# A change to a kernel

A Trainium2 kernel in raw Bass. Each change is traced through the code before it is run; then its result is given, and at the end why.

## The inputs

From the reference program:

~~~python
D_MODEL = 1024
BATCH = 1
SEQ = 512
DEPTH = 1
CHUNK = 64
D_CONV = 1024
CONV_WIDTH = 3
HEAD_DIM = 64
N_HEADS = 16
D_ATT = N_HEADS * HEAD_DIM
Q_BLOCK = 128
N_GROUPS = 4
EXPERTS_PER_GROUP = 8
N_EXPERTS = N_GROUPS * EXPERTS_PER_GROUP
TOP_K = 2
D_EXPERT = 512
MOE_BLOCK = 256
EPS = 1e-6
SPLITS = (D_CONV, D_CONV, D_CONV, D_ATT, D_ATT, D_ATT, N_HEADS, D_MODEL, D_MODEL)
D_IN_PROJ = sum(SPLITS)
DEPTH_2 = 2
RMS_EPS = 1e-6
M_HEADS = 4
M_HEAD_DIM = D_MODEL // 4
M_WIDTH = M_HEADS * M_HEAD_DIM
CONV_K = 4
P_GROUPS = 4
P_WINDOWS = (2, 4, 8, 16)
P_GROUP_DIM = D_MODEL // 4
P_WIDTH = P_GROUPS * P_GROUP_DIM
A_IN = 3 * M_WIDTH + 2 * M_HEADS + 2 * P_WIDTH
A_OUT_IN = M_WIDTH + P_WIDTH
C_HEADS = 8
QK_NOPE = 128
QK_ROPE = 64
QK_HEAD = QK_NOPE + QK_ROPE
V_HEAD = 128
Q_LORA = 384
KV_LORA = 256
C_WIDTH = C_HEADS * V_HEAD
C_IN = Q_LORA + KV_LORA + QK_ROPE + C_WIDTH
ROPE_THETA = 10000.0
N_A = (DEPTH_2 + 1) // 2
N_C = DEPTH_2 // 2
_drawn_inputs = setup_inputs
def setup_inputs(seed=0):
    out = dict(first_inputs(seed))
    for name, value in second_inputs(seed + 1).items():
        if name != "x":
            out[name + "_2"] = value
    return out
def setup_inputs(seed=0):
    import zlib
    import numpy as np
    out = dict(_drawn_inputs(seed))
    spreads = {}
    factors = {'conv_b': 3.604,
     'a_norm_g_2': 2.745,
     'a_conv_b_2': 4.515,
     'a_head_norm_g_2': 7.774,
     'a_skip_2': 8.0,
     'c_norm_g_2': 8.0,
     'c_q_norm_g_2': 8.0,
     'c_kv_norm_g_2': 8.0,
     'c_qn_g_2': 8.0,
     'c_kn_g_2': 8.0}
    for name, (base, spread) in spreads.items():
        noise = np.random.default_rng([zlib.crc32(name.encode()), seed]).standard_normal(out[name].shape)
        drawn = base * np.exp(spread * noise) if base else spread * noise
        out[name] = __import__('jax').numpy.asarray(drawn.astype(out[name].dtype))
    for name, factor in factors.items():
        out[name] = (out[name] * factor).astype(out[name].dtype)
    return out
~~~

## The kernel

This version passes the check below. Parts that the changes do not touch are left out, as marked.

~~~python
from contextlib import ExitStack
import numpy as np
import concourse.bass as bass
from concourse import mybir
F32 = mybir.dt.float32
F32R = mybir.dt.float32r
BF16 = mybir.dt.bfloat16
I32 = mybir.dt.int32
ALU = mybir.AluOpType
ACT = mybir.ActivationFunctionType
AX_X = mybir.AxisListType.X
P = 128
SEQ = 512
D = 1024
# ... lines 15 to 22 left out
FC = FE // P
# ... lines 24 to 43 left out
BASE = 16512
SLICE = 8192
RINGS = 3
BIG = 16384
# ... lines 48 to 88 left out
    n, steps, before = H1 * TT, [], ("qk", 0)
    after = {("qk", j): ("qk", j + 1) if j == 6 else ("gatt", j // 2) if j % 2 else ("v1", (j + 1) // 2) for j in range(1, 7)}
# ... lines 91 to 127 left out
def outputs_in_order():
# ... lines 129 to 139 left out
    o += [("h2T", 1, TT - 1), ("logits", 0), ("ranks", 0), ("table", 0), ("table", 1)]
# ... lines 141 to 167 left out
def banks_of(order):
    beside = {key for _, _, done, _, _, _ in head_steps() for key in done}
    used, place, turn, dense = [0] * 8, {}, 0, 0
    for key in order:
# ... lines 172 to 189 left out
        elif key[0] == "logits":
# ... lines 191 to 200 left out
def build_kernel(nc, t):
    with ExitStack() as ctx:
# ... lines 203 to 211 left out
        turned = ctx.enter_context(nc.psum_tensor("turned", [P, 1024], F32))
        bank = [turned[:, 512 * (i // 3):512 * (i // 3) + 512] if i in (0, 3)
                else ctx.enter_context(nc.psum_tensor(f"bank{i}", [P, 512], F32)) for i in range(8)]
# ... lines 215 to 284 left out
        ring_down = [big("down0", 7, shape=(P, FC, D)), big("down1", 2, shape=(P, FC, D))]
        gate_lo = [big("gate_lo0", 4, F32R), big("gate_lo1", 0, F32R)]
        up_lo = [big("up_lo0", 5, F32R), big("up_lo1", 1, F32R)]
        down_lo = [big("down_lo0", 7, F32R, (P, FC, D)), big("down_lo1", 2, F32R, (P, FC, D))]
        gate_hi = big("gate_hi", 3, F32R)
        up_hi = at("up_hi", [P, KC, FE], F32R, BASE)
        down_hi = at("down_hi", [P, FC, D], F32R, BASE + BIG)
# ... lines 292 to 473 left out
        for (name, *ix), n in ((k, n) for k, n in slice_no.items()):
# ... lines 475 to 480 left out
            if (name, *ix) in half_turn:
                last_of[n] = ("half", half_turn[(name, *ix)])
# ... lines 483 to 486 left out
        def bank_of(key):
            return bank[place_of[key][0]]
        def open_bank(pe, key):
# ... lines 490 to 492 left out
            return bank[b]
        def until_made(eng, key):
            eng.wait_ge(results, order[key] + 1)
            return bank_of(key)
# ... lines 497 to 529 left out
        gathered = sem("gathered")
        scattered = sem("scattered")
        x_turned, gate_done, up_done, down_done, sums_done = (sem(n) for n in ("x_turned", "gate_done", "up_done", "down_done", "sums_done"))
        gate_hi_made, up_hi_made, down_hi_made = sem("gate_hi_made"), sem("up_hi_made"), sem("down_hi_made")
        gate_lo_made, up_lo_made, down_lo_made = sem("gate_lo_made"), sem("up_lo_made"), sem("down_lo_made")
        x_hi_made, x_lo_made, gate_out, up_out = sem("x_hi_made"), sem("x_lo_made"), sem("gate_out"), sem("up_out")
# ... lines 536 to 555 left out
        def _(sp):
            def load_slice(n):
                src, _, _ = slices[n]
                if n >= RINGS and n not in range(slices1, slices1 + RINGS):
                    key = last_of[n - RINGS]
                    if key[0] == "half":
                        sp.wait_ge(sem("half_used"), key[1])
                    else:
                        sp.wait_ge(results, order[key] + 1)
                if isinstance(src, tuple):
                    for b, part in enumerate(src):
                        sp.dma_start(ring_view(raw, n)[:, :, b * P:(b + 1) * P], part).then_inc(w_landed[n % RINGS], 16)
                else:
                    sp.dma_start(ring_view(raw, n), src).then_inc(w_landed[n % RINGS], 16)
            def load_expert(e, p):
                sp.dma_start(ring_gate[p][:, :, :], gate_src(e)).then_inc(gate_landed[p], 16)
                sp.dma_start(ring_up[p][:, :, :], up_src(e)).then_inc(up_landed[p], 16)
                sp.dma_start(ring_down[p][:, :, :], down_src(e)).then_inc(down_landed[p], 16)
            gate_src = lambda e: t["w_e_gate"][bass.ds(e, 1)].rearrange("e (p c) n -> p (e c) n", p=P)
            up_src = lambda e: t["w_e_up"][bass.ds(e, 1)].rearrange("e (p c) n -> p (e c) n", p=P)
            down_src = lambda e: t["w_e_down"][bass.ds(e, 1)].rearrange("e (c p) n -> p (e c) n", p=P)
            def next_gate(e, p):
                sp.wait_ge(gate_done, each(e, 1, 1))
                sp.dma_start(ring_gate[p][:, :, :], gate_src(each(e, 1, 2))).then_inc(gate_landed[p], 16)
            def next_up(e, p):
                sp.wait_ge(up_done, each(e, 1, 1))
                sp.dma_start(ring_up[p][:, :, :], up_src(each(e, 1, 2))).then_inc(up_landed[p], 16)
            def next_down(e, p):
                sp.wait_ge(down_done, each(e, 1, 1))
                sp.dma_start(ring_down[p][:, :, :], down_src(each(e, 1, 2))).then_inc(down_landed[p], 16)
            for tt in range(TT):
                sp.dma_start(x_tok[:, tt, :], x_v[:, tt, :]).then_inc(x_loaded[tt], 16)
            for n in range(slices1):
                if n == slice_no[("conv_out", 0)]:
                    g0 = VECS.index("norm_ffn_g") * KC
                    sp.dma_start(gain_dram.rearrange("(c p) o -> p c o", p=P), t["vecs"][:, g0:g0 + KC].unsqueeze(2),
                                 allow_slow_non_contiguous=True).then_inc(sem("gain_row_made"), 16)
                if n == slice_no[("mix_out", 0, 0)]:
                    until_taken(sp, ("OT1", KC - 1))
                    sp.dma_start(x1_tok[:, :, :], x_v).then_inc(x_back, 16)
                    sp.wait_ge(sem("gain_row_made"), 16)
                    sp.dma_start(g_ffn[:, :], gain_dram.rearrange("d o -> o d").to_broadcast([P, D])).then_inc(sem("g_ffn_loaded"), 16)
                load_slice(n)
            sp.dma_start(w_router[:, :, :], t["w_router"]).then_inc(router_loaded, 16)
            until_taken(sp, ("att_out", KC - 1))
            load_expert(0, 0)
            sp.wait_ge(results, order[("mix_out", 1, TT - 1)] + 1)
            sp.dma_start(ring_down[1][:, :, :], down_src(1)).then_inc(down_landed[1], 16)
            for tt in range(TT):
                sp.wait_ge(sem("h2_rows"), tt + 1)
                sp.dma_start(h2_dram[tt * P:(tt + 1) * P, :], h2g[:, tt, :]).then_inc(h2_stored, 16)
# ... lines 607 to 613 stand in the diff
            next_gate((None, 0), 0)
            next_up((None, 0), 0)
            with sp.Fori(0, NE // 2 - 2) as i:
                for k in range(2):
                    e, p = (i, 1 + k), (1 + k) % 2
                    next_gate(e, p)
                    next_up(e, p)
                    next_down(expert(e, -1), 1 - p)
            next_gate((None, NE - 3), 1)
            next_up((None, NE - 3), 1)
            next_down((None, NE - 4), 0)
            sp.wait_ge(gate_done, NE - 1)
            sp.dma_start(down_last[:, :, :], down_src(NE - 1)).then_inc(sem("last_down_landed"), 16)
            sp.wait_ge(up_done, NE)
            load_slice(slices1)
            load_slice(slices1 + 1)
            sp.wait_ge(down_done, NE - 1)
            load_slice(slices1 + 2)
            count, expert_of = over_values(sp)
            with sp.If(count > 0):
                with sp.Fori(0, OVF) as i:
                    with sp.If(count > i):
                        sp.wait_ge(sem("ovf_free"), i + 1)
                        e = expert_of(i)
                        sp.dma_start(ring_gate[0][:, :, :], gate_src(e)).then_inc(sem("ovf_gate"), 16)
                        sp.dma_start(ring_up[0][:, :, :], up_src(e)).then_inc(sem("ovf_up"), 16)
                        sp.dma_start(ring_down[0][:, :, :], down_src(e)).then_inc(sem("ovf_down"), 16)
            sp.wait_ge(moe_done, 1)
            y_v = y_dram[0:TOPK * SEQ, :].rearrange("(k t p) d -> k p t d", k=TOPK, p=P)
            for tt in TILES2:
                sp.dma_start(y1_tok[:, tt, :], y_v[0, :, tt, :]).then_inc(sem(f"y1_loaded{tt}"), 16)
                sp.dma_start(y2_tok[:, tt, :], y_v[1, :, tt, :]).then_inc(sem(f"y2_loaded{tt}"), 16)
            for tt in range(TT):
                sp.wait_ge(sem("x3_made"), tt + 1)
                sp.dma_start(x3_dram[tt * P:(tt + 1) * P, :], x1_tok[:, tt, :]).then_inc(x3_stored, 16)
            first3 = slice_no[("w_out2", 0, 0)]
            for n in range(slices1 + RINGS, n_slices):
                load_slice(n)
                if n == first3:
                    until_taken(sp, ("zp", KC - 1))
                    sp.wait_ge(x3_stored, 16 * TT)
                    sp.dma_start(x4_tok[:, :, :], tok_view(x3_dram)).then_inc(sem("x3_back"), 16)
# ... lines 656 to 664 left out
        def _(pool):
# ... lines 666 to 684 left out
            pool.wait_ge(results, order[("logits", 0)] + 1)
            def gather():
                pool.indirect_dma_start(out=xg[:, :], out_offset=None, in_=h2_dram,
                                        in_offset=bass.IndirectOffsetOnAxis(ap=get_row[:, :], axis=0),
                                        bounds_check=SEQ - 1, oob_is_err=False).then_inc(gathered, 16)
# ... lines 690 to 730 left out
            pool.wait_ge(gathered, 16 * (NE // 2 + 1))
# ... lines 732 to 782 left out
        def _(act):
# ... lines 784 to 891 left out
            for i, _, done, now, pt, _ in plan:
                for key, q in now:
                    split_piece(slice_no[key], q)
                if i is not None:
# ... lines 896 to 901 left out
                    took(nc.scalar.activation(p_t[i % 4][:, 0:keys], bank_of(("S1", i))[:, 0:keys], ACT.Exp,
# ... lines 903 to 920 left out
            def attention(n_items, S, PT, O, p_buf, pT_buf, bias_made, scale, among):
                for step_ in range(n_items + LAG):
# ... lines 923 to 930 left out
                    if 0 <= i < n_items:
# ... lines 932 to 938 left out
                        took(nc.scalar.activation(p_buf[i % 4][:, 0:keys], bank_of((S, i))[:, 0:keys], ACT.Exp,
# ... lines 940 to 972 left out
            def gate_high(e, p, half):
                if half == 0:
                    act.wait_ge(gate_done, each(e, 1))
                    act.wait_ge(gate_landed[p], each((e[0], e[1] - p), 8, 16))
                cs = slice(half * KC // 2, min(half * KC // 2 + KC // 2, SPLIT_KC))
                copy(gate_hi[:, cs, :], ring_gate[p][:, cs, :]).then_inc(gate_hi_made, 1)
            def up_high(e, p):
                act.wait_ge(up_done, each(e, 1))
                act.wait_ge(up_landed[p], each((e[0], e[1] - p), 8, 16))
                for half in range(2):
                    cs = slice(half * KC // 2, min(half * KC // 2 + KC // 2, SPLIT_KC))
                    copy(up_hi[:, cs, :], ring_up[p][:, cs, :]).then_inc(up_hi_made, 1)
            def down_high(e, p):
                act.wait_ge(down_done, each(e, 1))
                act.wait_ge(down_landed[p], each((e[0], e[1] - p), 8, 16))
                for half in range(2):
                    cs = slice(half * FC // 2, (half + 1) * FC // 2)
                    copy(down_hi[:, cs, :], ring_down[p][:, cs, :]).then_inc(down_hi_made, 1)
            def x_high(e, p):
                if p == 0:
                    act.wait_ge(x_turned, e[1] // 2 + 1 if e[0] is None else e[0] + (e[1] // 2 + 1))
                copy(xs[p][:, :, 0:CAP], turned_of(p)).then_inc(x_hi_made, 1)
            def silu(e):
                act.wait_ge(sums_done, each(e, 1, 1))
                nc.scalar.activation(sg[:, :, :], bank[1][:, 0:FC * CAP].rearrange("p (f c) -> p f c", f=FC), ACT.Silu)\
                    .then_inc(silu_made, 1)
            def hx_high(e):
                act.wait_ge(gated_made, each(e, 1, 1))
                copy(hxs[:, :, 0:CAP], hx[:, :, :]).then_inc(hx_hi_made, 1)
            def gate_copy(e):
                act.wait_ge(gate_done, each(e, 1, 1))
                copy(g_sb[:, :], bank[2][:, :]).then_inc(gate_out, 1)
            def up_copy(e):
                act.wait_ge(up_done, each(e, 1, 1))
                copy(u_sb[:, :], bank[4][:, :]).then_inc(up_out, 1)
            def y_lows(e):
                act.wait_ge(down_done, each(e, 1, 1))
                copy(y_low[:, 0:512], bank[6][CAP:2 * CAP, :])
                copy(y_low[:, 512:1024], bank[7][CAP:2 * CAP, :]).then_inc(y_low_made, 1)
            def period(e, p):
                silu(expert(e, -1))
                gate_high(expert(e, 1), 1 - p, 0)
                hx_high(expert(e, -1))
                gate_copy(e)
                x_high(expert(e, 1), 1 - p)
                gate_high(expert(e, 1), 1 - p, 1)
                up_copy(e)
                up_high(expert(e, 1), 1 - p)
                y_lows(expert(e, -1))
                down_high(e, p)
            gate_high((None, 0), 0, 0)
            gate_high((None, 0), 0, 1)
            up_high((None, 0), 0)
            down_high((None, 0), 0)
            for b in range(8):
# ... lines 1028 to 1036 stand in the diff
            with act.Fori(0, NE // 2 - 1) as i:
                for k in range(2):
                    period((i, 1 + k), (1 + k) % 2)
            last = (None, NE - 1)
            silu(expert(last, -1))
            gate_copy(last)
            act.wait_ge(gate_done, NE)
            act.wait_ge(sem("last_down_landed"), 16)
            for half in range(2):
                cs = slice(half * FC // 2, (half + 1) * FC // 2)
                copy(down_hi_last[:, cs, :], down_last[:, cs, :]).then_inc(down_hi_made, 1)
                if half == 0:
                    up_copy(last)
                    hx_high(expert(last, -1))
            silu(last)
            act.wait_ge(gated_made, NE)
            copy(hxs_last[:, :, 0:CAP], hx[:, :, :]).then_inc(hx_hi_made, 1)
            y_lows(expert(last, -1))
            split(slices1, n_slices)
            act.wait_ge(down_done, NE)
            act.wait_ge(y_made, NE - 1)
            copy(y_low[:, 0:512], bank[3][CAP:2 * CAP, :])
            copy(y_low[:, 512:1024], bank[5][CAP:2 * CAP, :]).then_inc(y_low_made, 1)
            count, _ = over_values(act)
            with act.If(count > 0):
                with act.Fori(0, OVF) as i:
                    with act.If(count > i):
                        act.wait_ge(sem("ovf_gate_made"), i + 1)
                        nc.scalar.activation(sg[:, :, :], bank[2][:, 0:FC * CAP].rearrange("p (f c) -> p f c", f=FC),
                                             ACT.Silu).then_inc(sem("ovf_silu"), 1)
                        act.wait_ge(sem("ovf_y_made"), i + 1)
                        copy(ys[0][:, 0:512], bank[6][0:CAP, :])
                        copy(ys[0][:, 512:1024], bank[7][0:CAP, :]).then_inc(sem("ovf_ys"), 1)
            step(nc.scalar.activation(mark[:, 3:4], const[:, C_ONE:C_ONE + 1], ACT.Sqrt))
            act.wait_ge(moe_done, 1)
            made = 0
            for tt in TILES2:
                made += 1
                act.wait_ge(sem("x2_made"), made)
                if tt == TILE_ON_PE:
                    squares(x2_psum[:, :], junk2[:, :], tt)
                else:
                    squares(x1_tok[:, tt, :], junk2[:, :], tt)
# ... lines 1080 to 1319 left out
        def _(pe):
# ... lines 1321 to 1351 left out
            def token_wide(name, n, cols, terms, ready=None, before={}, after=None, tile_ready=None, between={}):
                banks = [bank_of((name, n, tt)) for tt in range(TT)]
# ... lines 1354 to 1392 left out
            def idle_turns(out, n):
                for _ in range(n):
                    pe.transpose(out[:, 0:P], ident, ident)
# ... lines 1396 to 1424 left out
            idle_turns(bank[7], 27)
# ... lines 1426 to 1436 left out
            def dense_group(key, g):
                wh, wl = weights(slice_no[slice_of(key)]) if g == 0 else (ring_view(r, slice_no[slice_of(key)]) for r in (w_hi, w_lo))
                out = open_bank(pe, key) if g == 0 else bank_of(key)
# ... lines 1440 to 1492 left out
            def logits_of(tt):
                for h in range(2):
                    until_taken(pe, ("h2T", h, tt))
                out = open_bank(pe, ("logits", 0)) if tt == 0 else bank_of(("logits", 0))
                for c in range(KC):
                    ins = pe.matmul(out[:, tt * 36:(tt + 1) * 36], h2T[:, tt, c, :], w_router[:, c, :], start=c == 0, stop=c == KC - 1)
                return ins
            def after_mix(tt):
                if tt >= 1:
                    turn_x1(1, tt - 1)
                if tt == 2:
                    pe.wait_ge(sem("router_scaled"), 1)
                if tt >= 2:
                    logits_of(tt - 2)
            def turn_first():
                for tt in range(TT):
                    turn_x1(0, tt)
            mix_terms = [(mixT_hi, mixT_lo, 0), (mixT_hi, mixT_lo, 4)]
            token_wide("mix_out", 0, 512, mix_terms, chunk_taken("att_out"))
            token_wide("mix_out", 1, 512, mix_terms, before={1: turn_first}, after=after_mix)
            turn_x1(1, TT - 1)
            logits_of(TT - 2)
            logits_of(TT - 1).then_inc(results, 1)
            pe.wait_ge(sem("hots_made"), 1)
            out = open_bank(pe, ("ranks", 0))
            for tt in range(TT):
                for b in range(tt + 1):
                    pe.matmul(out[:, tt * NE:(tt + 1) * NE], up_b[:, :] if b == tt else ones_b[:, :],
                              hots[:, b, :, :].rearrange("p g e -> p (g e)"), start=b == 0, stop=b == tt)
            for b in range(TT):
                ins = pe.matmul(out[:, TT * NE:(TT + 1) * NE], ones_b[:, :], hots[:, b, :, :].rearrange("p g e -> p (g e)"),
                                start=b == 0, stop=b == TT - 1)
            ins.then_inc(results, 1)
            pe.wait_ge(sem("slots_made"), 1)
            out = open_bank(pe, ("table", 0))
            for q in range(TOPK * TT):
                ins = pe.matmul(out[0:CAP, 0:NE], hot_slot[:, q, :], hot_block[:, q, 0:NE], start=q == 0, stop=q == TOPK * TT - 1)
            ins.then_inc(results, 1)
            until_taken(pe, ("logits", 0))
            idle_turns(bank_of(("logits", 0)), 26)
            pe.wait_ge(sem("slots_made"), 2)
            out = open_bank(pe, ("table", 1))
# ... lines 1535 to 1540 stand in the diff
                rows = xg[:, :].rearrange("t (p c) -> t c p", c=KC)
                return pe.transpose(turned[:, c * P:(c + 1) * P], rows[:, c, :], ident)
            def turn_rows(done):
                rows = xg[0:CAP, :].rearrange("t (p c) -> t c p", c=KC)
                for c in range(KC):
                    ins = pe.transpose(bank[0][:, c * CAP:(c + 1) * CAP], rows[:, c, :], ident[0:CAP, 0:CAP])
                ins.then_inc(done, 1)
            def up_product(out, w, x, done):
                for f in range(FC):
                    for c in range(KC):
                        ins = pe.matmul(out[:, f * CAP:(f + 1) * CAP], w[:, c, f * P:(f + 1) * P], x[:, c, :],
                                        start=c == 0, stop=c == KC - 1)
                ins.then_inc(done, 1)
            def down_product(w, x, done):
                for a in range(2):
                    for f in range(FC):
                        ins = pe.matmul(bank[6 + a][0:CAP, :], x[:, f, :], w[:, f, a * 512:(a + 1) * 512],
                                        start=f == 0, stop=f == FC - 1)
                ins.then_inc(done, 1)
            def row_product(out, x, wh, wl, w, c, e, low_made):
                if c % (KC // 2) == 0:
                    pe.wait_ge(low_made, each(e, 2, 1 + c // (KC // 2)))
                if c >= SPLIT_KC:
                    return pe.matmul(out[:, :], x[:, c, :].bitcast(F32), w[:, c, :], start=False, stop=c == KC - 1)
                pe.matmul(out[:, :], x[:, c, :], wh[:, c, :], start=c == 0, stop=False)
                return pe.matmul(out[:, :], x[:, c, :], wl[:, c, :], start=False, stop=c == KC - 1)
            def both_halves(out, x, wh, wl, w, e, low_made, done):
                for c in range(KC):
                    ins = row_product(out, x, wh, wl, w, c, e, low_made)
                ins.then_inc(done, 1)
            def gate_waits(e, p):
                pe.wait_ge(gate_out, each(e, 1))
                pe.wait_ge(x_lo_made, each(e, 1, 1))
            def gate_product(e, p):
                gate_waits(e, p)
                both_halves(bank[2], xs[p], gate_hi, gate_lo[p], ring_gate[p], e, gate_lo_made, gate_done)
            def sum_waits(e):
                pe.wait_ge(gate_out, each(e, 1, 1))
                pe.wait_ge(up_out, each(e, 1, 1))
                pe.wait_ge(gated_made, each(e, 1))
            def sum_of(k):
                src, f = (g_sb, u_sb)[k // FC], k % FC
                return pe.matmul(bank[1][:, k * CAP:(k + 1) * CAP], src[:, f * P:(f + 1) * P], twice[:, :], start=True, stop=True)
# ... lines 1584 to 1588 left out
            def turn_waits(e):
                pe.wait_ge(x_lo_made, each(e, 1))
                pe.sem_inc(turn, 1)
                pe.wait_ge(gathered, each(e, 8, 16))
                pe.sem_inc(turn, 1)
            def gate_among(e, p, turn_next):
                gate_waits(e, p)
                for c in range(KC):
                    ins = row_product(bank[2], xs[p], gate_hi, gate_lo[p], ring_gate[p], c, e, gate_lo_made)
                    if c == KC - 1:
                        ins.then_inc(gate_done, 1)
                    if c == 1:
                        sum_waits(expert(e, -1))
                        if turn_next:
                            turn_waits(expert(e, 1))
                    if c % 2 == 1:
                        for k in (c - 1, c):
                            ins = sum_of(k)
                            if k == KC - 1:
                                ins.then_inc(sums_done, 1)
                        if turn_next:
                            for k in (c - 1, c):
                                ins = turn_pair(k)
                                if k == KC - 1:
                                    ins.then_inc(x_turned, 1)
            def down_both(e, p):
                pe.wait_ge(hx_lo_made, each(e, 1, 1))
                pe.wait_ge(y_made, each(e, 1))
                for f in range(FC):
                    if f % (FC // 2) == 0:
                        pe.wait_ge(down_lo_made, each(e, 2, 1 + f // (FC // 2)))
                    for w in (down_hi, down_lo[p]):
                        for a in range(2):
                            ins = pe.matmul(bank[6 + a][:, :], hxs[:, f, :], w[:, f, a * 512:(a + 1) * 512],
                                            start=f == 0 and w is down_hi, stop=f == FC - 1 and w is not down_hi)
                ins.then_inc(down_done, 1)
            def up_both(e, p):
                both_halves(bank[4], xs[p], up_hi, up_lo[p], ring_up[p], e, up_lo_made, up_done)
            def period(e, p):
                gate_among(e, p, turn_next=p == 1)
                up_both(e, p)
                down_both(expert(e, -1), 1 - p)
            pe.wait_ge(sem("routed"), 1)
            pe.wait_ge(gathered, 16)
# ... lines 1633 to 1638 stand in the diff
                for k in range(2):
                    period((i, 1 + k), (1 + k) % 2)
            last = (None, NE - 1)
            gate_among(last, 1, turn_next=False)
            up_both(last, 1)
            sums(last)
            down_both(expert(last, -1), 0)
            pe.wait_ge(hx_lo_made, NE)
            for f in range(FC):
                if f % (FC // 2) == 0:
                    pe.wait_ge(down_lo_made, 2 * (NE - 1) + 1 + f // (FC // 2))
                for w in (down_hi_last, down_lo_last):
                    for a in range(2):
                        ins = pe.matmul(bank[(3, 5)[a]][:, :], hxs_last[:, f, :], w[:, f, a * 512:(a + 1) * 512],
                                        start=f == 0 and w is down_hi_last, stop=f == FC - 1 and w is not down_hi_last)
            ins.then_inc(down_done, 1)
            count, _ = over_values(pe)
            with pe.If(count > 0):
                with pe.Fori(0, OVF) as i:
                    with pe.If(count > i):
                        pe.wait_ge(sem("ovf_x"), i * 16 + 16)
                        pe.sem_inc(turn, 1)
                        turn_rows(sem("ovf_turned"))
                        pe.wait_ge(sem("ovf_xt"), i + 1)
                        pe.wait_ge(sem("ovf_gate"), i * 16 + 16)
                        up_product(bank[2], ring_gate[0], xT, sem("ovf_gate_made"))
                        pe.wait_ge(sem("ovf_up"), i * 16 + 16)
                        up_product(bank[4], ring_up[0], xT, sem("ovf_up_made"))
                        pe.wait_ge(sem("ovf_hx"), i + 1)
                        pe.wait_ge(sem("ovf_down"), i * 16 + 16)
                        down_product(ring_down[0], hx, sem("ovf_y_made"))
            pe.wait_ge(moe_done, 1)
            idle_turns(bank[6], 22)
            for a in range(2):
                pe.matmul(bank[3 * a][:, :], ident, x1_tok[:, TILE_ON_PE, a * 512:(a + 1) * 512], start=True, stop=False)
            pe.wait_ge(sem("w_diag_made"), TOPK)
            pe.wait_ge(sem(f"y1_loaded{TILE_ON_PE}"), 16)
            for a in range(2):
                pe.matmul(bank[3 * a][:, :], w_diag[:, 0, :], y1_tok[:, TILE_ON_PE, a * 512:(a + 1) * 512], start=False, stop=False)
            pe.wait_ge(sem(f"y2_loaded{TILE_ON_PE}"), 16)
            for a in range(2):
                ins = pe.matmul(bank[3 * a][:, :], w_diag[:, 1, :], y2_tok[:, TILE_ON_PE, a * 512:(a + 1) * 512], start=False, stop=True)
            ins.then_inc(sem("x2_summed"), 1)
            pe.wait_ge(sem("x2_made"), 2 * TT - 2)
            idle_turns(bank[6], 24)
# ... lines 1684 to 1844 left out
        def _(dve):
# ... lines 1846 to 2090 left out
            src = until_made(dve, ("logits", 0))
            took(V.tensor_tensor(lg[:, :, :], src[:, 0:TT * 36].rearrange("p (t n) -> p t n", t=TT),
                                 rstd[:, 0:TT].unsqueeze(2).to_broadcast([P, TT, 36]), ALU.mult), ("logits", 0))
            until_taken(dve, ("logits", 0))
# ... lines 2095 to 2104 left out
                step(V.tensor_reduce(low, cand_, AX_X, ALU.min))
                step(V.tensor_tensor(one, over_t(back[:, 0:n], n), on_row(low, n), ALU.is_equal))
            g_top, low, g_val, top1, top2, dif, e2, den = (sm[:, k, 0:4] for k in range(8))
            step(V.tensor_reduce(g_top, lg_g, AX_X, ALU.max))
            first_of(lg_g, g_top, NG, cand_g[:, :, :], one_g[:, :, :], low)
            V.tensor_tensor(cand_g[:, :, :], lg_g, on_row(g_top, NG), ALU.subtract).then_inc(sem("router_e1"), 1)
            step(V.tensor_tensor(wide[:, :, :, :], lg_e, one_g[:, :, :].unsqueeze(3).to_broadcast([P, TT, NG, EPG]), ALU.mult))
            step(V.tensor_reduce(les[:, :, :], wide[:, :, :, :].rearrange("p t g e -> p t e g"), AX_X, ALU.add))
            step(V.tensor_reduce(top1, les[:, :, :], AX_X, ALU.max))
            first_of(les[:, :, :], top1, EPG, cand[:, :, :], one1[:, :, :], low)
            step(V.scalar_tensor_tensor(out=les2[:, :, :], in0=one1[:, :, :], scalar=MASKED, in1=les[:, :, :],
                                        op0=ALU.mult, op1=ALU.add))
            step(V.tensor_reduce(top2, les2[:, :, :], AX_X, ALU.max))
            first_of(les2[:, :, :], top2, EPG, cand[:, :, :], one2[:, :, :], low)
            for k, one in enumerate((one1, one2)):
                ins = V.tensor_tensor(hot[:, k, :, :, :], one[:, :, :].unsqueeze(2).to_broadcast([P, TT, NG, EPG]),
                                      one_g[:, :, :].unsqueeze(3).to_broadcast([P, TT, NG, EPG]), ALU.mult)
            step(ins)
            V.tensor_tensor(hots[:, :, :, :], hot[:, 0, :, :, :], hot[:, 1, :, :, :], ALU.add).then_inc(sem("hots_made"), 1)
            V.tensor_tensor(dif, top2, top1, ALU.subtract).then_inc(sem("router_e3"), 1)
            dve.wait_ge(sem("router_e2"), 1)
            step(V.memset(ones_e[:, :], 1.0))
            step(V.tensor_reduce(g_val, eg[:, :, :], AX_X, ALU.add))
            step(V.reciprocal(g_val, g_val))
            src = until_made(dve, ("ranks", 0))
            of_expert = hot[:, :, :, :, :].rearrange("p k t g e -> p k t (g e)")
            wide2 = hot_slot[:, :, 0:NE].rearrange("p (k t) e -> p k t e", k=TOPK)
            V.tensor_scalar(counts[:, 8:], src[:, TT * NE:(TT + 1) * NE], -1.0, None, ALU.add)
            step(V.tensor_tensor(wide2, of_expert, src[:, 0:TT * NE].rearrange("p (t e) -> p t e", t=TT).unsqueeze(1)
                                 .to_broadcast([P, TOPK, TT, NE]), ALU.mult))
            step(V.tensor_reduce(counts[:, 0:8], hot_slot[:, :, 0:NE], AX_X, ALU.add))
            step(V.tensor_scalar(blocks[:, :], counts[:, :], 1.0 / CAP, 0.5 / CAP - 0.5, ALU.mult, ALU.add))
            step(V.tensor_scalar(blocks[:, :], blocks[:, :], ROUNDER, None, ALU.add))
            took(V.tensor_scalar(blocks[:, :], blocks[:, :], -ROUNDER, None, ALU.add), ("ranks", 0))
            until_taken(dve, ("ranks", 0))
            def low_half(lo, raw_, hi, e, half, hi_made_, lo_made_):
                n = hi.shape[1] // 2
                cs = slice(half * n, min(half * n + n, SPLIT_KC))
                dve.wait_ge(hi_made_, each(e, 2, 1 + half))
                V.tensor_tensor(lo[:, cs, :], raw_[:, cs, :], hi[:, cs, :].bitcast(F32), ALU.subtract).then_inc(lo_made_, 1)
            def gate_low_half(e, p, half):
                low_half(gate_lo[p], ring_gate[p], gate_hi, e, half, gate_hi_made, gate_lo_made)
# ... lines 2147 to 2152 stand in the diff
            def down_low(e, p):
                for half in range(2):
                    low_half(down_lo[p], ring_down[p], down_hi, e, half, down_hi_made, down_lo_made)
            def x_low(e, p):
                dve.wait_ge(x_hi_made, each(e, 1, 1))
                V.tensor_tensor(xs[p][:, :, CAP:], turned_of(p),
                                xs[p][:, :, 0:CAP].bitcast(F32), ALU.subtract).then_inc(x_lo_made, 1)
            def gated(e):
                dve.wait_ge(silu_made, each(e, 1, 1))
                V.tensor_tensor(hx[:, :, :], sg[:, :, :], bank[1][:, FC * CAP:].rearrange("p (f c) -> p f c", f=FC), ALU.mult)\
                    .then_inc(gated_made, 1)
            def hx_low(e):
                dve.wait_ge(hx_hi_made, each(e, 1, 1))
                V.tensor_tensor(hxs[:, :, CAP:], hx[:, :, :], hxs[:, :, 0:CAP].bitcast(F32), ALU.subtract).then_inc(hx_lo_made, 1)
            def y_sum(e, p):
                dve.wait_ge(y_low_made, each(e, 1, 1))
                dve.wait_ge(scattered, each(e, 16, 16))
                for a in range(2):
                    ins = V.tensor_tensor(ys[p][:, a * 512:(a + 1) * 512], bank[6 + a][0:CAP, :], y_low[:, a * 512:(a + 1) * 512], ALU.add)
                ins.then_inc(y_made, 1)
            def period(e, p):
                gated(expert(e, -1))
                hx_low(expert(e, -1))
                gate_low_half(expert(e, 1), 1 - p, 0)
                x_low(expert(e, 1), 1 - p)
                gate_low_half(expert(e, 1), 1 - p, 1)
                up_low(expert(e, 1), 1 - p)
                y_sum(expert(e, -1), 1 - p)
                down_low(e, p)
            start, slot, low_row, high_row = (sm[:, k, :] for k in range(10, 14))
            row = const[:, C_ROW:C_SPARE]
            V.scalar_tensor_tensor(out=slot, in0=blocks[:, 0:8], scalar=-float(CAP), in1=counts[:, 0:8], op0=ALU.mult, op1=ALU.add)
            step(V.scalar_tensor_tensor(out=low_row, in0=blocks[:, 0:8], scalar=0.5, in1=row, op0=ALU.is_lt, op1=ALU.mult))
            V.tensor_tensor(hot_slot[:, :, :], over_q(iota, CAP), on_q(slot, CAP), ALU.is_equal)
            V.tensor_tensor(hot_block[:, :, 0:NE], of_expert.rearrange("p k t e -> p (k t) e"), on_q(low_row, NE), ALU.mult)\
                .then_inc(sem("slots_made"), 1)
            step(V.tensor_scalar(novf[:, :], blocks[:, 8:], 0.0, None, ALU.max))
            step(V.tensor_tensor_scan(incl[:, :], ones_e[:, :], novf[:, :], 0.0, ALU.mult, ALU.add))
            step(V.tensor_tensor(first[:, :], incl[:, :], novf[:, :], ALU.subtract))
            V.tensor_tensor(twice[:, :], ident[:, 0:CAP], ident[:, CAP:2 * CAP], ALU.add)
            src = until_made(dve, ("table", 0))
            step(V.tensor_scalar(slot_p[:, :], src[0:CAP, 0:2], -1.0, 0.0, ALU.add, ALU.max))
            step(V.tensor_scalar(slot_q[:, :], slot_p[:, :], float(SEQ), -float(SEQ), ALU.is_ge, ALU.mult))
            for x in range(2):
                V.tensor_tensor(get_row[half_rows(x), :], slot_q[:, x:x + 1], slot_p[:, x:x + 1], ALU.add).then_inc(sem("get_ready"), 1)
            took(V.tensor_scalar(slot_r[:, 0:NE], src[0:CAP, 0:NE], -1.0, None, ALU.add), ("table", 0))
            V.memset(mark[:, 6:7], 0.0).then_inc(sem("routed"), 1)
            gate_low_half((None, 0), 0, 0)
            step(V.tensor_tensor(starts_e[:, :, :].rearrange("p (k t) e -> p k t e", k=TOPK), of_expert,
                                 first[:, :].unsqueeze(1).unsqueeze(1).to_broadcast([P, TOPK, TT, NE]), ALU.mult))
            V.tensor_reduce(start, starts_e[:, :, :], AX_X, ALU.add)
            step(V.tensor_tensor(high_row, row, low_row, ALU.subtract))
            step(V.tensor_tensor(start, start, blocks[:, 0:8], ALU.add))
            step(V.tensor_tensor(hot_block[:, :, NE:], over_q(iota[:, 1:17], 16), on_q(start, 16), ALU.is_equal))
            V.tensor_tensor(hot_block[:, :, NE:], hot_block[:, :, NE:], on_q(high_row, 16), ALU.mult).then_inc(sem("slots_made"), 1)
            gate_low_half((None, 0), 0, 1)
            src = until_made(dve, ("table", 1))
            took(V.tensor_scalar(slot_r[:, NE:], src[0:CAP, 0:NBLK - NE], -1.0, None, ALU.add), ("table", 1))
            until_taken(dve, ("table", 1))
            step(V.tensor_scalar(slot_u[:, :], slot_r[:, :], 0.0, None, ALU.is_lt))
            step(V.scalar_tensor_tensor(out=slot_u[:, :], in0=slot_u[:, :], scalar=const[0:CAP, C_SPARE:C_SPARE + 1], in1=slot_r[:, :],
                                        op0=ALU.mult, op1=ALU.add))
            step(V.tensor_scalar(slot_g[:, :], slot_u[:, :], float(SEQ), None, ALU.is_ge))
            step(V.scalar_tensor_tensor(out=slot_g[:, :], in0=slot_g[:, :], scalar=-float(SEQ), in1=slot_u[:, :], op0=ALU.mult, op1=ALU.add))
            V.tensor_copy(table[:, :, 1], slot_u[:, :])
            V.tensor_copy(table[:, :, 0], slot_g[:, :]).then_inc(sem("table_made"), 1)
            dve.wait_ge(sem("router_e4"), 1)
            step(V.tensor_scalar(den, e2, 1.0, None, ALU.add))
            step(V.reciprocal(den, den))
            step(V.tensor_tensor(tok_w[:, 0, :], den, g_val, ALU.mult))
            step(V.tensor_tensor(tok_w[:, 1, :], tok_w[:, 0, :], e2, ALU.mult))
            x_low((None, 0), 0)
            step(V.tensor_tensor(ovt[:, :, :], incl[:, :].unsqueeze(1).to_broadcast([P, 16, NE]),
                                 iota[:, 0:16].unsqueeze(2).to_broadcast([P, 16, NE]), ALU.is_le))
            step(V.tensor_reduce(ovs[:, 0:16], ovt[:, :, :], AX_X, ALU.add))
            step(V.tensor_scalar(ovs[:, 0:16], ovs[:, 0:16], float(NE - 1), None, ALU.min))
# ... lines 2229 to 2237 stand in the diff
                    period((i, 1 + k), (1 + k) % 2)
            last = (None, NE - 1)
            gated(expert(last, -1))
            hx_low(expert(last, -1))
            low_half(down_lo_last, down_last, down_hi_last, last, 0, down_hi_made, down_lo_made)
            dve.wait_ge(hx_lo_made, NE - 1)
            gated(last)
            dve.wait_ge(hx_hi_made, NE)
            V.tensor_tensor(hxs_last[:, :, CAP:], hx[:, :, :], hxs_last[:, :, 0:CAP].bitcast(F32), ALU.subtract).then_inc(hx_lo_made, 1)
            low_half(down_lo_last, down_last, down_hi_last, last, 1, down_hi_made, down_lo_made)
            y_sum(expert(last, -1), 0)
            dve.wait_ge(y_low_made, NE)
            dve.wait_ge(scattered, 16 * NE)
            for a in range(2):
                ins = V.tensor_tensor(ys[1][:, a * 512:(a + 1) * 512], bank[(3, 5)[a]][0:CAP, :], y_low[:, a * 512:(a + 1) * 512], ALU.add)
            ins.then_inc(y_made, 1)
            count, _ = over_values(dve)
            with dve.If(count > 0):
                with dve.Fori(0, OVF) as i:
                    with dve.If(count > i):
                        dve.wait_ge(sem("ovf_turned"), i + 1)
                        V.tensor_copy(xT[:, :, :], bank[0][:, :].rearrange("p (c n) -> p c n", c=KC)).then_inc(sem("ovf_xt"), 1)
                        dve.wait_ge(sem("ovf_silu"), i + 1)
                        dve.wait_ge(sem("ovf_up_made"), i + 1)
                        V.tensor_tensor(hx[:, :, :], sg[:, :, :], bank[4][:, 0:FC * CAP].rearrange("p (f c) -> p f c", f=FC), ALU.mult)\
                            .then_inc(sem("ovf_hx"), 1)
            for q in range(TOPK):
                V.tensor_scalar(w_diag[:, q, :], ident, tok_w[:, q, TILE_ON_PE:TILE_ON_PE + 1], None, ALU.mult)\
                    .then_inc(sem("w_diag_made"), 1)
            dve.wait_ge(moe_done, 1)
            split(slices1, n_slices)
            made = 0
            for tt in TILES2:
                if tt == TILE_ON_PE:
                    dve.wait_ge(sem("x2_summed"), 1)
                    made += 1
                    V.tensor_tensor(x2g_tok[:, tt, :], x2_psum[:, :], gfin[:, :], ALU.mult).then_inc(sem("x2_made"), 1)
                    continue
                dve.wait_ge(sem(f"y1_loaded{tt}"), 16)
                step(V.scalar_tensor_tensor(out=x1_tok[:, tt, :], in0=y1_tok[:, tt, :], scalar=tok_w[:, 0, tt:tt + 1],
                                            in1=x1_tok[:, tt, :], op0=ALU.mult, op1=ALU.add))
                dve.wait_ge(sem(f"y2_loaded{tt}"), 16)
                made += 1
# ... lines 2281 to 2518 left out
            def rope_tables(k):
                for n, (c, half) in enumerate(((0, 0), (1, 1), (0, 1), (1, 0))):
                    ins = V.tensor_tensor(qtab[:, n, :, :], cs_t[:, c, :, :], bc(gr[:, k, half * HALF:(half + 1) * HALF]), ALU.mult)
# ... lines 2522 to 2658 left out
~~~

## The check

Each version is built for the chip and then run in the instruction-level simulator with its race detector on. The run must end, and the outputs must be finite and agree with the reference within bounds. A version can fail by a data race, a semaphore race, a deadlock, NaN or inf, wrong values, a read of memory that it has not written, or a refusal by the build. The simulator fills memory that was never written with NaN and refuses most reads of bytes that still belong to an earlier tile.

## Change 1, to the kernel above

~~~diff
--- before.py
+++ after.py
@@ -607,7 +607,6 @@
             sp.wait_ge(results, order[("logits", 0)] + 1)
             sp.dma_start(ring_up[1][:, :, :], up_src(1)).then_inc(up_landed[1], 16)
             sp.wait_ge(h2_stored, 16 * TT)
-            sp.wait_ge(gathered, 16)
             sp.dma_start(ring_gate[1][:, :, :], gate_src(1)).then_inc(gate_landed[1], 16)
             sp.wait_ge(sem("over_made"), 1)
             sp.dma_start(gfin[:, :], t["norm_final_g"].unsqueeze(0).to_broadcast([P, D])).then_inc(gfin_loaded, 16)
@@ -1028,9 +1027,9 @@
                 act.wait_ge(drained[b], moe_drained(b))
             act.wait_ge(sem("routed"), 1)
             x_high((None, 0), 0)
+            x_high((None, 1), 1)
+            gate_high((None, 1), 1, 0)
             gate_copy((None, 0))
-            gate_high((None, 1), 1, 0)
-            x_high((None, 1), 1)
             gate_high((None, 1), 1, 1)
             up_copy((None, 0))
             up_high((None, 1), 1)
@@ -1535,6 +1534,7 @@
             for q in range(TOPK * TT):
                 ins = pe.matmul(out[0:CAP, 0:NBLK - NE], hot_slot[:, q, :], hot_block[:, q, NE:], start=q == 0, stop=q == TOPK * TT - 1)
             ins.then_inc(results, 1)
+            idle_turns(bank_of(("logits", 0)), 16)
             for b in range(8):
                 pe.wait_ge(drained[b], moe_drained(b))
             def turn_pair(c):
@@ -1633,6 +1633,7 @@
             for c in range(KC):
                 ins = turn_pair(c)
             ins.then_inc(x_turned, 1)
+            idle_turns(bank[6], 12)
             gate_product((None, 0), 0)
             up_both((None, 0), 0)
             with pe.Fori(0, NE // 2 - 1) as i:
@@ -2147,6 +2148,8 @@
             def gate_low(e, p):
                 for half in range(2):
                     gate_low_half(e, p, half)
+            def down_low_half(e, p, half):
+                low_half(down_lo[p], ring_down[p], down_hi, e, half, down_hi_made, down_lo_made)
             def up_low(e, p):
                 for half in range(2):
                     low_half(up_lo[p], ring_up[p], up_hi, e, half, up_hi_made, up_lo_made)
@@ -2229,9 +2232,10 @@
             step(V.tensor_copy(ovs[:, 16:17], incl[:, NE - 1:NE]))
             V.tensor_copy(over[:, 0:17], ovs[:, 0:17]).then_inc(sem("over_made"), 1)
             up_low((None, 0), 0)
-            down_low((None, 0), 0)
+            down_low_half((None, 0), 0, 0)
             x_low((None, 1), 1)
             gate_low((None, 1), 1)
+            down_low_half((None, 0), 0, 1)
             up_low((None, 1), 1)
             with dve.Fori(0, NE // 2 - 1) as i:
                 for k in range(2):
~~~

### Trace

1. The hunks, in order.
- SP loses `sp.wait_ge(gathered, 16)` before the load of `ring_gate[1]`.
- ACT moves `x_high((None, 1), 1)` and the first half of `gate_high((None, 1), 1, 0)` ahead of `gate_copy((None, 0))`. This touches `turned`, `xs[1]`, `gate_hi`, `g_sb` and bank 2.
- PE gains 16 idle transposes into the logits bank after `("table", 1)`.
- PE gains 12 idle transposes into `bank[6]` after `x_turned`.
- DVE gains the helper `down_low_half`.
- DVE moves the second half of expert 0's down low part behind `x_low` and `gate_low` of expert 1.

2. Does the lost SP wait guard bytes under `ring_gate[1]`? `gate_lo1` is at big slot 0, but the declaration of `ring_gate` is left out, as are those of `h2g` and `xg`. Retained before the load are `sp.wait_ge(results, order[("logits", 0)] + 1)` and `sp.wait_ge(h2_stored, 16 * TT)`. The second means all reads of `h2g` by the stores have landed. The gather reads `h2_dram` and writes `xg`, neither of which is visibly a gate buffer. `gate_landed[1]` still receives one 16 for expert 1, so its count is unchanged. No printed overlap supports a failure here; the placement stays unseen.

3. Can the ACT order deadlock? `gate_high((None,1),1,0)` waits for `gate_done` 1 and `gate_landed[1]` 16. Product 0 needs `gate_out` 0, `x_lo_made` 1 and `gate_lo_made` 1 and 2. Those come from `x_high` of expert 0 and both gate halves, all issued earlier. `gate_copy` also waits for `gate_done` 1. PE's later `gate_among` waits for `gate_out` 1, which `gate_copy` gives without needing that product. No cycle arises. Overwriting `gate_hi` after `gate_done` 1 is also safe, since product 0 and the low halves it awaited are finished.

4. What orders the moved `x_high((None, 1), 1)`? With `p == 1` it has no wait of its own: `if p == 0:` holds the only `x_turned` wait. The preceding `x_high((None, 0), 0)` waited for `x_turned` 1, so both experts' transposes are present. The value is therefore right.

5. Who else reads `turned` then? DVE runs `x_low((None, 0), 0)`: `dve.wait_ge(x_hi_made, each(e, 1, 1))` gives 1, then it reads `turned_of(p)`. That wait opens exactly when ACT's first `x_high` finishes, and ACT's next instruction is now the second `x_high`.
Before the change, `gate_copy` stood between and waited for `gate_done` 1; product 0 waits for `x_lo_made` 1, so DVE had finished. Now neither read waits for the other.
The tensor is `[P, 1024]`, made of banks 0 and 3. The transposes fill `turned[:, c * P:(c + 1) * P]` for c = 0..7, each carrying 128 gathered rows, two experts of CAP = 64. The body of `turned_of` is left out, but each expert needs all eight c, so its columns lie in both banks.

6. Do two reads matter? The Trainium skill's PSUM page says any two different engines among TensorE, ScalarE and VectorE on one bank and quadrant at once raise `PSUM_COLLISION`, ScalarE reads against VectorE reads included, even at disjoint columns, and that readers get wrong data. Both instructions cover all 128 partitions. The hazard is real on the chip; the printed check does not state that a read pair counts.
In the loop, `x_high` follows `gate_high(..., 0)`, whose `gate_done` wait implies the previous `x_low`. The new prologue alone loses that order.

7. Do the 16 idle turns overwrite a live result? The logits were taken before the earlier 26 turns, by `until_taken(pe, ("logits", 0))`. If `("table", 1)` had the same bank, columns 0 to 127 would be lost before DVE's `until_made(dve, ("table", 1))`. The placement lines are left out, so this is possible but not shown. Table 0 already had to survive the 26 turns while DVE was reading it.

8. The 12 turns into `bank[6]` follow all eight `drained` waits, and the next writer is `down_both` on the same PE. MATMULs complete in program order, as the skill's TensorE page says. This closes.

9. DVE: the halves increment `down_lo_made` to 1 and then 2 as before. `down_hi_made` 2 comes from `down_high((None, 0), 0)`, ahead of everything moved. `gate_low` of expert 1 waits for `gate_hi_made` 3 and 4; ACT supplies both after product 0, with no need of the delayed half. PE's `down_both` for expert 0 comes inside the loop, after `gate_among` and `up_both`. ACT's next overwrite of `down_hi` waits for `down_done` 1. This closes.

10. The counts and dependencies hold. The leading fault is step 5: unordered ACT and DVE reads of banks 0 and 3. Step 7 is weaker because it rests on unseen placement. The forecast is a bank conflict, with real doubt over whether a pair of reads is reported.

Verdict before the run: it fails with a data race (chance of passing: 45 in 100).

### Result

The version failed with a data race.

~~~text
PsumBankConflict: PSUM bank conflict (core 0): DVE READ(turned) and the earlier Activation READ(turned) both use PSUM bank 0, partitions 0-31, and nothing orders them: the earlier instruction is Activation instruction #338 and engine DVE is only synchronized with Activation instructions through #337.
Prior Instruction I-1792 : ACT Activation out=[dt.float32r@xs1_163_set:[[1024, 128], [128, 8], [1, 64]]] in=[dt.float32@turned_set+64:[[1024, 128], [128, 8], [1, 64]], 0, 1, 0] func=ActivationFunctionType.Copy  update:S[x_hi_made]++1
Current Instruction I-12367 : DVE TensorTensor wait:S[x_hi_made]>=1 out=[dt.float32r@xs0_162_set+64:[[1024, 128], [128, 8], [1, 64]]] in=[dt.float32@turned_set:[[1024, 128], [128, 8], [1, 64]], dt.float32@xs0_162_set:[[1024, 128], [128, 8], [1, 64]]] op=AluOpType.subtract  update:S[x_lo_made]++1
~~~

## Trying a fix

Step 5 found it: I-1792 is the moved `x_high((None, 1), 1)` reading `turned` at +64, I-12367 is `x_low((None, 0), 0)`, released by `x_hi_made` 1. ACT needs DVE's `x_lo_made` 1 before that second read; waiting there keeps the new order ahead of `gate_copy`.

~~~diff
--- before.py
+++ after.py
@@ -1028,4 +1028,5 @@
             act.wait_ge(sem("routed"), 1)
             x_high((None, 0), 0)
+            act.wait_ge(x_lo_made, 1)
             x_high((None, 1), 1)
             gate_high((None, 1), 1, 0)
~~~

The first `x_low` now ends before ACT reads `turned` again, and the second `x_low` already waits for `x_hi_made` 2. The `x_lo_made` increment to 2 therefore follows the new wait, so its count is safe. No deadlock is expected: product 0 needed `x_lo_made` 1 before `gate_copy` anyway. DVE had passed its table 1 read, which speaks against step 7. Some doubt remains over later parts of the change and the unseen placement of `ring_gate[1]`. Chance of passing: 88 in 100.

The patched version passed the check.

The run confirms that the added wait orders the two reads and that no count stalls; the patched version was not run on a chip. It cures the fault and keeps every hunk of the change. What it gives up is the overlap of ACT's second `x_high` with DVE's first `x_low`. The idle turns and the lost `gathered` wait passed only together with the rest; no run tested either alone.

## Why change 1 failed

The rule is from the PSUM page: two engines may not access one bank and quadrant at the same time, two reads included.

Before the change, `gate_copy((None, 0))` and the first half of `gate_high` stood between ACT's two reads of `turned`. Each waits for `gate_done` 1, and product 0 waits for `x_lo_made` 1, so DVE's first `x_low` had finished.

A chip would be exposed too; this kernel was not run on one.

The trace in hindsight. The verdict was right, by the right cause. Steps 5 and 6 decided it and hold. The result settles step 6's doubt: the checker does count a pair of reads. CAP = 64, used in step 5 though its definition is left out, agrees with the 64-column patterns in the message. Step 7 rested on left-out bank placement. The patched version keeps the same 16 idle turns and passed, so no overwrite of table 1 shows in the simulator. Step 2 rested on left-out buffer addresses; the patched version also lacks that `gathered` wait, and the check found no fault there. Neither point is shown for a chip.

To carry over. When an access to PSUM is moved ahead of instructions whose waits ordered it behind another engine's access to the same bank and quadrant, check that something still orders the two, even when both are reads. Disjoint columns within a bank and quadrant do not help.
